# A change to a kernel

A Trainium2 kernel in raw Bass for eight cores. Each change is traced through the code before it is run; then its result is given, and at the end why.

## The inputs

From the reference program:

~~~python
D_MODEL = 1024
BATCH = 1
SEQ = 512
DEPTH = 1
CHUNK = 64
EPS = 1e-6
NEG_INF = -1e30
SSD_EXPAND = 2
D_SSD = SSD_EXPAND * D_MODEL
SSD_HEAD_DIM = 64
SSD_HEADS = D_SSD // SSD_HEAD_DIM
SSD_GROUPS = 4
SSD_STATE = 128
CONV_K = 4
CONV_DIM = D_SSD + 2 * SSD_GROUPS * SSD_STATE
ATTN_HEAD_DIM = 64
ATTN_HEADS = D_MODEL // ATTN_HEAD_DIM
ATTN_KV_HEADS = 4
ROPE_DIM = ATTN_HEAD_DIM // 4
ROPE_THETA = 500000.0
IDX_HEADS = 8
IDX_DIM = 64
DSA_MAX_TOPK = 256
QBLOCK = 128
IN_SIZES = (D_SSD, CONV_DIM, SSD_HEADS,
            ATTN_HEADS * ATTN_HEAD_DIM, ATTN_KV_HEADS * ATTN_HEAD_DIM, ATTN_KV_HEADS * ATTN_HEAD_DIM,
            IDX_HEADS * IDX_DIM, IDX_DIM, IDX_HEADS,
            D_MODEL, D_MODEL)
IN_DIM = sum(IN_SIZES)
PEER_HEADS = 8
PEER_TOPK = 16
N_KEYS = 128
N_EXPERTS = N_KEYS * N_KEYS
PEER_DKEY = 128
PEER_BLOCK = 128
kernel_name = "hybrid_ssd_dsa_peer_adaln_block"
~~~

The reference program's inputs, by name, type and shape, before any split over the cores:

~~~text
x: float32 [1, 512, 1024]
c: float32 [1, 1024]
positions: int32 [1, 512]
w_ada: float32 [1, 1024, 6144]
b_ada: float32 [1, 6144]
g_norm1: float32 [1, 1024]
g_norm2: float32 [1, 1024]
w_in: float32 [1, 1024, 9320]
conv_w: float32 [1, 4, 3072]
conv_b: float32 [1, 3072]
dt_bias: float32 [1, 32]
a_log: float32 [1, 32]
d_skip: float32 [1, 32]
g_ssd: float32 [1, 2048]
q_norm_g: float32 [1, 64]
k_norm_g: float32 [1, 64]
w_ssd_br: float32 [1, 2048, 1024]
w_attn_br: float32 [1, 1024, 1024]
w_out: float32 [1, 1024, 1024]
w_peer_q: float32 [1, 1024, 1024]
peer_subkeys: float32 [1, 8, 2, 128, 64]
peer_u: float32 [1, 16384, 1024]
peer_v: float32 [1, 16384, 1024]
~~~

## The kernel

This version passes the check below. Parts that the changes do not touch are left out, as marked.

~~~python
from contextlib import ExitStack
from itertools import islice
import numpy as np
import concourse.bass as bass
from concourse import mybir
P = 128
CORES = 8
T, D = 512, 1024
OWN = T // CORES
OWN0 = T - OWN
NT, NK = T // P, D // P
EPS = 1e-6
BIG = 1e30
SSD_H, SSD_P, SSD_G, SSD_N = 32, 64, 4, 128
D_SSD = SSD_H * SSD_P
NY = D_SSD // P
GH = SSD_H // SSD_G
NX = (D_SSD + 2 * SSD_G * SSD_N) // P
CONV_K = 4
AH, KVH, DH = 16, 4, 64
HH = AH // 2
IH = 8
# ... lines 23 to 30 left out
CW = 512
# ... lines 32 to 34 left out
THIRD = 2 * D
# ... lines 36 to 42 left out
OWN_PRODUCTS = ("z0", "z1", "gs", "ga")
# ... lines 44 to 48 left out
def unit_names():
    u = []
# ... lines 51 to 61 stand in the diff
    u += [("br_a", j) for j in range(8)] + [("br_s", j) for j in range(16)]
    u += [("out", 4 * n + j) for n, j in OUT_UNITS] + [("pq", j) for j in range(8)]
    return u
SIDE = [("br_a", 7), ("out", OUT_UNITS[0][1]), ("out", OUT_UNITS[1][1])]
ALL_UNITS = unit_names()
UNITS = [u for u in ALL_UNITS if u not in SIDE]
UNIT_AT = {n: i for i, n in enumerate(UNITS)}
VEC_ORDER = {u: i for i, u in enumerate(u for u in UNITS if u[0] == "ada0")}
ROW_ORDER = {u: i for i, u in enumerate(u for u in UNITS if u[0] == "row")}
SPLIT = {u: i for i, u in enumerate(u for u in UNITS if u[0] == "b" or u[0].startswith("xs"))}
KV_ORDER = {u: i for i, u in enumerate(u for u in UNITS if u[0] == "kv")}
PE_UNITS = [u for u in ALL_UNITS if u not in SPLIT and u not in VEC_ORDER and u not in ROW_ORDER and u not in KV_ORDER]
# ... lines 74 to 80 stand in the diff
    def __init__(self, eng, sem):
        self.eng, self.sem, self.n = eng, sem, 0
# ... lines 83 to 86 left out
    def wait(self, behind=0):
        if self.n > behind:
            self.eng.wait_ge(self.sem, self.n - behind)
def build(nc, A):
    F, R, U32, I32 = mybir.dt.float32, mybir.dt.float32r, mybir.dt.uint32, mybir.dt.int32
# ... lines 92 to 94 left out
    def at(name, shape, kb, dt=F):
        return nc.alloc_sbuf_tensor_at(name, shape, dt, offset=BASE + int(kb * KB))
    cpos = [64 * KB]
    def const(name, shape, dt=F):
        n = 4 * int(np.prod(shape[1:]))
        t = nc.alloc_sbuf_tensor_at(name, shape, dt, offset=BASE + cpos[0])
        cpos[0] += (n + 31) // 32 * 32
        assert cpos[0] <= 85 * KB, name
        return t
    hTh, hTl = at("hTh", [P, NK, T], 0, R), at("hTl", [P, NK, T], 16, R)
    ring = at("ring", [P, RING, UW], 32)
    ident, ones, tri, after = const("ident", [P, P]), const("ones", [P, P]), const("tri", [P, P]), const("after", [P, P])
    fold = const("fold", [P, P])
    eps = const("eps", [P, 1])
    iota16 = const("iota16", [P, PK])
    mod, cT = const("mod", [P, NK, 2]), const("cT", [P, NK])
    part, a1 = const("part", [P, 2, 2]), const("a1", [P, NK])
    pack = const("pack", [P, PACK_W])
    field = {n: pack[:, o:o + w] for n, o, w in PACK_AT}
# ... lines 114 to 123 stand in the diff
    side0 = nc.alloc_sbuf_tensor_at("side0", [P, UW], F, offset=BASE + cpos[0])
    dt, ad, w_small = const("dt", [P, NT, SSD_H]), const("ad", [P, NT, SSD_H]), const("w_small", [P, NK, NSMALL])
    sm = const("sm", [P, 96])
    xT = at("xT", [P, NK, T], 85)
    acc = at("acc", [P, 2, AC // 2], 133)
    cTz = at("cTz", [P, NK, 32], 143)
    xsq = at("xsq", [P, NK, T], 101)
    rms = at("rms", [P, 2, T], 149)
    xdec = at("xdec", [P, NT, CW], 85)
    btok = at("btok", [P, NT, SSD_G, SSD_N], 101)
# ... lines 134 to 140 stand in the diff
    st, xsk = at("st", [P, CW], 141), at("xsk", [P, CW], 143)
    mT = at("mT", [P, SSD_H, OWN], 149)
    kk = at("kk", [P, NT, KVH + 1, DH], 157)
    qq = at("qq", [P, HH + IH // 2, DH], 162)
    vt = at("vt", [P, NT, KVH * DH], 165)
# ... lines 146 to 155 left out
    ctok = at("ctok", [P, CW], 192)
    cacC = at("cacC", [P, SSD_G, OWN], 190)
# ... lines 158 to 160 left out
    hsq = at("hsq", [P, NT * KVH + HH, DH], 196)
    rot = at("rot", [P, 4, 32, ROT], 202)
    spl = at("spl", [P, 4, P], 141)
    rl = at("rl", [P, 4, T], 149)
    sco, work = at("sco", [P, T], 196), at("work", [P, T], 198)
# ... lines 166 to 172 stand in the diff
    x1, h2h, h2T = at("x1", [P, CW], 165), at("h2h", [P, CW], 167), at("h2T", [P, 4, P], 169)
    x1sq = at("x1sq", [P, CW], 171)
    subk = at("subk", [P, PH, NKEYS], 149)
    pq, pqT = at("pq", [P, CW], 171), at("pqT", [P, QH, P], 173)
# ... lines 177 to 190 left out
    rows = [at(f"row{i}", [P, D], kb) for i, kb in enumerate(row_kb)]
    NB, OVER_RING = len(row_kb), len(row_kb) - RING
    ctx = ExitStack()
    with ctx:
        bank = [ctx.enter_context(nc.psum_tensor(f"bank{i}", [P, 512], F)) for i in range(8)]
# ... lines 196 to 200 left out
        first_in, small_in = sem("first_in"), sem("small_in")
# ... lines 202 to 205 left out
        kv_hi, kv_lo = sem("kv_hi"), sem("kv_lo")
        late_in, row_mm, row_out, row_added = sem("late_in"), sem("row_mm"), sem("row_out"), sem("row_added")
        row_scaled, h_hi = sem("row_scaled"), sem("h_hi")
        h_lo, w_hi, w_lo = sem("h_lo"), sem("w_hi"), sem("w_lo")
        sq_done, sq_pair, ssq_done, mean_done = sem("sq_done"), sem("sq_pair"), sem("ssq_done"), sem("mean_done")
        root_done, h_ready = sem("root_done"), sem("h_ready")
        kv_done, kv_out, small_done, small_out = sem("kv_done"), sem("kv_out"), sem("small_done"), sem("small_out")
        qi_done, qi_out, q_done, q_out = sem("qi_done"), sem("qi_out"), sem("q_done"), sem("q_out")
        rope_arg, rope_done, k_ready, q_ready = sem("rope_arg"), sem("rope_done"), sem("k_ready"), sem("q_ready")
        sp_dve, sp_act, ad_done = sem("sp_dve"), sem("sp_act"), sem("ad_done")
        c_done, c_first, c_conv, c_ready = sem("c_done"), sem("c_first"), sem("c_conv"), sem("c_ready")
        tile_done, tile_first, conv_done, silu_done = sem("tile_done"), sem("tile_first"), sem("conv_done"), sem("silu_done")
        suf_done, suf_exp, seg_done, seg_exp = sem("suf_done"), sem("suf_exp"), sem("seg_done"), sem("seg_exp")
        cb_done, m_done, w_done = sem("cb_done"), sem("m_done"), sem("w_done")
        tp_done, tp_out = sem("tp_done"), sem("tp_out")
# ... lines 221 to 232 left out
        sc_done, sc_out = sem("sc_done"), sem("sc_out")
        idx_ready, side_in, gexp_done, dot_done = sem("idx_ready"), sem("side_in"), sem("gexp_done"), sem("dot_done")
# ... lines 235 to 241 stand in the diff
            product_done[name] = (own_done, b + 1)
        def unit(u):
            return side[SIDE.index(u)][:] if u in SIDE else ring[:, UNIT_AT[u] % RING]
        def wait_unit(eng, u):
            if u in SIDE:
                eng.wait_ge(side_in, 16 * len(SIDE))
                return
            i = UNIT_AT[u]
            eng.wait_ge(unit_in[i % RING], 16 * (i // RING + 1))
        def lo_hi(t, h):
            return t[64 * h:64 * h + 64]
        @block.sync
        def _(sp):
            sp.dma_start(cT[:], A["cT"]).then_inc(c_in, 16)
            def load(i):
                if i >= RING:
                    old = UNITS[i - RING]
                    if old in VEC_ORDER:
                        sp.wait_ge(ada_used, VEC_ORDER[old] + 1)
                    elif old in ROW_ORDER:
                        sp.wait_ge(row_added, ROW_ORDER[old] + 1)
                    elif old in KV_ORDER:
                        sp.wait_ge(kv_lo, KV_ORDER[old] + 1)
                    elif old in SPLIT:
                        sp.wait_ge(w_lo, SPLIT[old] + 1)
                    elif old in PE_ORDER:
                        sp.wait_ge(unit_used, PE_ORDER[old] + 1)
                    else:
                        sp.wait_ge(*product_done[old[0]])
                sp.dma_start(ring[:, i % RING], A["units"][i]).then_inc(unit_in[i % RING], 16)
            x3 = A["xT"].rearrange("p (k t) -> p k t", k=NK)
            for k in range(0, NK, 2):
                sp.dma_start(xT[:, k:k + 2], x3[:, k:k + 2]).then_inc(x_in[k // 2], 16)
# ... lines 275 to 299 stand in the diff
                    sp.wait_ge(cb_done, 1)
                    sp.wait_ge(w_done, 1)
                    for n, u in enumerate(SIDE):
                        sp.dma_start(side[n][:], A["side"][n]).then_inc(side_in, 16)
                if UNITS[i] == ("pq", 0):
                    sp.wait_ge(y_out, SSD_G)
                    sp.dma_start(subk[:], A["subkeys"].rearrange("p (h n) -> p h n", n=NKEYS)).then_inc(subk_in, 16)
                load(i)
            sp.wait_ge(out_made, 1)
            sp.dma_start(A["out"], outh[:]).then_inc(out_done, 16)
            sp.wait_ge(out_done, 16)
        @block.gpsimd
        def _(pool):
# ... lines 313 to 328 left out
            pool.sem_inc(consts_made, 1)
            def low_part(u):
                m = SPLIT[u]
                pool.wait_ge(w_hi, m + 1)
                pool.tensor_tensor(wlo[m % 2][:], unit(u), whi[:, m % 2].bitcast(F), ALU.subtract).then_inc(w_lo, 1)
            for u in UNITS:
                if u in SPLIT:
                    low_part(u)
                elif u in ROW_ORDER:
                    row, k = u[1] // NK, u[1] % NK
                    if k == 0:
# ... lines 340 to 344 left out
                        pool.tensor_scalar(ada[:], unit(u), cT[:, 0:1], 0.0, ALU.mult, ALU.add).then_inc(row_added, 1)
                    else:
                        pool.wait_ge(row_scaled, ROW_ORDER[u] - row)
                        pool.wait_ge(row_added, ROW_ORDER[u])
                        pool.tensor_tensor(ada[:], ada[:], unit(u), ALU.add).then_inc(row_added, 1)
# ... lines 350 to 365 left out
        def _(act):
            step = Steps(act, act_step)
            act.wait_ge(c_in, 16)
            act.activation(cT[:], cT[:], ACT.Silu).then_inc(cond_done, 1)
            for k in range(NK):
                if k % 2 == 0:
                    act.wait_ge(x_in[k // 2], 16)
                act.activation(xsq[:, k], xT[:, k], ACT.Square).then_inc(sq_done, 1)
# ... lines 374 to 376 left out
            act.activation(rms[:, 0], bank[7][:], ACT.Sqrt, scale=1.0 / D, bias=eps[:]).then_inc(root_done, 1)
            def high_part(u):
                m = SPLIT[u]
                wait_unit(act, u)
                if m >= 2:
                    act.wait_ge(tile_done, m - 1)
                elif m:
                    act.wait_ge(kv_done, NK // 2 - 1 + NT)
                else:
                    act.wait_ge(kv_done, NK // 2 - 1)
                act.activation(whi[:, m % 2], unit(u), ACT.Copy).then_inc(w_hi, 1)
            tile_unit = list(SPLIT)
            def kv_high(j):
                wait_unit(act, ("kv", j))
                if j >= 2:
                    act.wait_ge(kv_done, j - 1)
                act.activation(whi[:, j % 2], unit(("kv", j)), ACT.Copy).then_inc(kv_hi, 1)
            for n in range(NK // 2):
                act.wait_ge(ada_used, 4 * n + 4)
                act.activation(acc[:, n % 2], bank[5 + n % 2][:, 0:AC // 2], ACT.Copy).then_inc(ada_out, 1)
                act.wait_ge(mod_out, n + 1)
                for k in (2 * n, 2 * n + 1):
                    act.activation(xT[:, k], xT[:, k], ACT.Copy, scale=a1[:, k:k + 1]).then_inc(x_scaled, 1)
                if n == 0:
                    kv_high(0)
                for k in (2 * n, 2 * n + 1):
                    act.wait_ge(h_ready, k + 1)
                    act.activation(hTh[:, k], xT[:, k], ACT.Copy).then_inc(h_hi, 1)
# ... lines 405 to 423 stand in the diff
            act.wait_ge(sp_dve, 1)
            act.activation(spl[:, 0], spl[:, 1], ACT.Exp, scale=-1.0).then_inc(sp_act, 1)
# ... lines 426 to 444 stand in the diff
                if n >= 2:
                    act.wait_ge(silu_done, n - 1)
                act.activation(cacc[:, n % 2], bank[n % 2][:], ACT.Identity, scale=convw[:, m, 3:4],
                               bias=convb[:, m:m + 1]).then_inc(tile_first, 1)
                if 0 < n < len(tile_unit) - 2:
                    high_part(tile_unit[n + 2])
            def silu(n):
                act.wait_ge(conv_done, n + 1)
                if n >= 6:
                    act.wait_ge(xt_done, n - 5)
                act.activation(bT[:, n] if n < 4 else xsl[:, n % 2], cacc[:, n % 2], ACT.Silu).then_inc(silu_done, 1)
            tp_dst = [kT[:, 0], kT[:, 1], kiT[:], qT[:].rearrange("p j c -> p (j c)"), qiT[:].rearrange("p j c -> p (j c)")]
            tp_dst += [btok[:, k].rearrange("p g n -> p (g n)") for k in range(NT)]
            def tp_evac(n):
# ... lines 459 to 477 stand in the diff
                if j % NK:
                    wait_unit(act, ("row", j))
                    act.activation(unit(("row", j)), unit(("row", j)), ACT.Copy, scale=cT[:, j % NK:j % NK + 1]).then_inc(row_scaled, 1)
# ... lines 481 to 484 left out
            for h in range(2):
                act.activation(lo_hi(eacs, h), lo_hi(bank[3], h)[:, 96 + 16 * h:112 + 16 * h], ACT.Exp).then_inc(suf_exp, 1)
# ... lines 487 to 491 left out
            def state_copy(g):
# ... lines 493 to 495 left out
                act.activation(st[:], bank[5][:], ACT.Copy).then_inc(st_out, 1)
            def y_square(g):
# ... lines 498 to 501 left out
                act.activation(ysq[p0], y[p0, CW * (g % 2):CW * (g % 2) + CW], ACT.Square,
                               accum_out=sm[p0, 64 + g:65 + g]).then_inc(ysq_done, 1)
            def y_sqrt(g):
                p0 = slice(64 * (g // 2), 64 * (g // 2) + 64)
                act.wait_ge(ysq_done, g + 1)
                act.activation(sm[p0, 72 + g:73 + g], sm[p0, 64 + g:65 + g], ACT.Sqrt, scale=1.0 / CW, bias=eps[p0]).then_inc(root_done, 1)
            def y_transposed(g):
                act.wait_ge(yt_done, g + 1)
                act.activation(yT[:, 4 * g:4 * g + 4].rearrange("p j t -> p (j t)"), bank[6][:, 0:256], ACT.Copy).then_inc(yt_out, 1)
# ... lines 511 to 514 left out
            for t in range(NY):
                a = t - ATTN0
                if 0 <= a < HH:
# ... lines 518 to 520 left out
                    act.activation(pexp[:, a % 2], pm[:, a % 2], ACT.Exp, bias=sm[:, 16 + a:17 + a],
                                   accum_out=sm[:, 24 + a:25 + a]).then_inc(exp_done, 1)
                if a == HH + 1:
                    act.wait_ge(quarters_done, 1)
                    act.activation(attnT[:].rearrange("p j c -> p (j c)"), bank[4][:], ACT.Copy).then_inc(quarters_out, 1)
# ... lines 526 to 589 left out
            for s in range(SLOTS):
# ... lines 591 to 594 left out
                act.activation(place[:, s % 8], fold[:, 0:OWN], ACT.Copy, scale=coef[:, s:s + 1]).then_inc(placed, 1)
        @block.vector
        def _(dve):
            step = Steps(dve, dve_step)
            def do(ins):
                step(ins)
                step.wait()
            def normalise(k):
                step(dve.tensor_tensor(xT[:, k], xT[:, k], rms[:, 1], ALU.mult))
            def kv_low(j):
                dve.wait_ge(kv_hi, j + 1)
                dve.tensor_tensor(wlo[j % 2][:], unit(("kv", j)), whi[:, j % 2].bitcast(F), ALU.subtract).then_inc(kv_lo, 1)
            def h_tiles(n):
# ... lines 608 to 613 left out
                dve.sem_inc(mod_out, 1)
                for k in (2 * n, 2 * n + 1):
                    dve.wait_ge(x_scaled, k + 1)
                    dve.scalar_tensor_tensor(xT[:, k], mask[:], mod[:, k, 0:1], xT[:, k], ALU.mult, ALU.add).then_inc(h_ready, 1)
                if n == 0:
                    kv_low(0)
                for k in (2 * n, 2 * n + 1):
                    dve.wait_ge(h_hi, k + 1)
                    dve.tensor_tensor(hTl[:, k], xT[:, k], hTh[:, k].bitcast(F), ALU.subtract).then_inc(h_lo, 1)
            do(dve.memset(cTz[:], 0.0))
            dve.wait_ge(cond_done, 1)
            dve.tensor_copy(cTz[:, :, 0:1], cT[:].unsqueeze(2)).then_inc(cond_done, 1)
            for k in range(0, NK, 2):
                dve.wait_ge(sq_done, k + 2)
                dve.tensor_tensor(xsq[:, k], xsq[:, k], xsq[:, k + 1], ALU.add).then_inc(sq_pair, 1)
            dve.wait_ge(root_done, 1)
# ... lines 630 to 636 stand in the diff
                    normalise(2 * n + 2)
                    normalise(2 * n + 3)
                    kv_low(n + 1)
            do(dve.tensor_copy(posf[:], posi[:]))
# ... lines 641 to 655 left out
            dve.sem_inc(rope_arg, 2)
            NKH = NT * KVH
            def head_norm(blocks, c0, n, gain):
                for x3, c in blocks:
                    m = x3.shape[1]
                    step(dve.tensor_tensor(hsq[:, c:c + m], x3, x3, ALU.mult))
                step.wait()
                do(dve.tensor_reduce(sm[:, c0:c0 + n], hsq[:, c0:c0 + n], AX.X, ALU.add))
                do(dve.tensor_scalar(sm[:, c0:c0 + n], sm[:, c0:c0 + n], 1.0 / DH, EPS, ALU.mult, ALU.add))
                dve.sem_inc(mean_done, 1)
                dve.wait_ge(root_done, 2 if c0 == 0 else 3)
                do(dve.reciprocal(sm[:, c0:c0 + n], sm[:, 32 + c0:32 + c0 + n]))
                for x3, c in blocks:
                    m = x3.shape[1]
                    step(dve.tensor_tensor(x3, x3, sm[:, c:c + m].unsqueeze(2).to_broadcast([P, m, DH]), ALU.mult))
                step.wait()
                for x3, c in blocks:
                    step(dve.tensor_tensor(x3, x3, gain[:].unsqueeze(1).to_broadcast([P, x3.shape[1], DH]), ALU.mult))
                step.wait()
            def rope(blocks):
                for x3, t, r0 in blocks:
                    n = x3.shape[1]
                    cs, sn = (tab[:, t].unsqueeze(1).to_broadcast([P, n, ROT]) for tab in (cosT, sinT))
                    t1, t2 = x3[:, :, 0:ROT], x3[:, :, ROT:2 * ROT]
                    for k, (x, tab) in enumerate(((t1, cs), (t2, sn), (t2, cs), (t1, sn))):
                        step(dve.tensor_tensor(rot[:, k, r0:r0 + n], x, tab, ALU.mult))
                step.wait()
                for x3, t, r0 in blocks:
                    n = x3.shape[1]
                    step(dve.tensor_tensor(x3[:, :, 0:ROT], rot[:, 0, r0:r0 + n], rot[:, 1, r0:r0 + n], ALU.subtract))
                    step(dve.tensor_tensor(x3[:, :, ROT:2 * ROT], rot[:, 2, r0:r0 + n], rot[:, 3, r0:r0 + n], ALU.add))
                step.wait()
            dve.wait_ge(kv_out, 2 * NT)
            head_norm([(kk[:, t, 0:KVH], KVH * t) for t in range(NT)], 0, NKH, kg)
            dve.wait_ge(rope_done, 2)
            dve.wait_ge(small_out, 2)
            rope([(kk[:, t], t, (KVH + 1) * t) for t in range(NT)])
            dve.sem_inc(k_ready, 1)
# ... lines 694 to 701 left out
            dve.sem_inc(sp_dve, 1)
# ... lines 703 to 710 left out
            do(dve.scalar_tensor_tensor(ad[:], dt[:], -1.0, alog[:].unsqueeze(1).to_broadcast([P, NT, SSD_H]), ALU.mult, ALU.mult))
            step(dve.tensor_copy(adz[:, 0:NT - 1], ad[:, 0:NT - 1]))
            do(dve.tensor_copy(adz[0:64, NT - 1], ad[0:64, NT - 1]))
# ... lines 714 to 734 stand in the diff
                for k in range(1, CONV_K):
                    ins = dve.scalar_tensor_tensor(cacc[:, n % 2, k:], bank[n % 2][:, 0:T - k], convw[:, m, 3 - k:4 - k],
                                                   cacc[:, n % 2, k:], ALU.mult, ALU.add)
                    if k < CONV_K - 1:
                        do(ins)
                    else:
                        ins.then_inc(conv_done, 1)
            def index_scores():
# ... lines 743 to 749 left out
                dve.sem_inc(ixs_done, 1)
            def index_mask():
                dve.wait_ge(fold_done, 1)
                do(dve.tensor_tensor(sco[:], bank[6][:], mask[:], ALU.mult))
                dve.sem_inc(ixm_done, 1)
# ... lines 755 to 762 left out
            def select():
# ... lines 764 to 770 left out
                do(dve.tensor_scalar(eqm[:], mask[:], -1.0, BIG, ALU.add, ALU.mult))
                do(dve.tensor_tensor(mb[:], mb[:], eqm[:], ALU.min))
            def mod_row(row, b, n):
# ... lines 774 to 781 stand in the diff
            conv(3)
# ... lines 783 to 788 left out
            dve.sem_inc(w_done, 1)
            def own_pairs():
# ... lines 791 to 793 left out
                for g in range(SSD_G):
                    dve.wait_ge(seg_exp, g + 1)
                    m8 = mT[64:128, GH * g:GH * g + GH]
                    dve.tensor_tensor(m8, m8, cbm[64:128, g].unsqueeze(1).to_broadcast([64, GH, OWN]), ALU.mult).then_inc(m_done, 1)
            def state_in(n):
# ... lines 799 to 812 left out
                dve.sem_inc(xt_out, 1)
# ... lines 814 to 816 left out
            def y_in(g):
                p0, c, _ = group(g)
# ... lines 819 to 823 left out
                dve.sem_inc(y_out, 1)
                dve.wait_ge(own_out, q + 1)
                dve.tensor_tensor(y[p0, c], y[p0, c], z[p0, c], ALU.mult).then_inc(yz_done, 1)
            def y_norm(g):
                p0, c, (ss, ms, rt, rs) = group(g)
                dve.wait_ge(root_done, g + 4)
# ... lines 830 to 959 left out
        def _(pe):
# ... lines 961 to 970 left out
            def free(name, j, ins):
                ins.then_inc(product_done[name][0] if LAST[name] == (name, j) else unit_used, 1)
            def pair(name, j, units, lhs, b, width=CW):
                wait_unit(pe, (name, j))
                n = UW // (2 * width)
                w = unit((name, j)).rearrange("p (k h c) -> p k h c", k=n, h=2)
                for a in range(n):
                    k = n * (j % units) + a
                    for h in range(2):
                        ins = pe.matmul(lo_hi(b, h)[:, 0:width], lhs(k), w[:, a, h], start=(k == 0), stop=(k == n * units - 1))
                free(name, j, ins)
            own = lambda k: xT[:, k, OWN0:T]
            def ada_unit(n, i):
                wait_unit(pe, ("ada0", 4 * n + i))
                w = unit(("ada0", 4 * n + i)).rearrange("p (f k c) -> p f k c", f=2, k=2)
                for f in range(2):
# ... lines 987 to 990 left out
            def ada_group(n):
                if n >= 2:
                    pe.wait_ge(mod_out, n - 1)
                for i in range(4):
                    ada_unit(n, i)
            def mod_cols(n):
                pe.wait_ge(ada_out, n + 1)
# ... lines 998 to 1027 stand in the diff
                pair("qi", j, 4, own, bank[5], 256)
            pe.wait_ge(small_in, 16)
            for t in range(NT):
                for k in range(NK):
                    ins = pe.matmul(bank[4][:, 96 * t:96 * t + 96], xT[:, k, t * P:(t + 1) * P], w_small[:, k, 0:96],
                                    start=(k == 0), stop=(k == NK - 1))
            for h in range(2):
                for k in range(NK):
# ... lines 1036 to 1052 stand in the diff
                if n == 0:
                    pe.wait_ge(h_lo, NK)
                pe.wait_ge(w_lo, n + 1)
                hi, lo = (w.rearrange("p (k c) -> p k c", k=NK) for w in (whi[:, n % 2], wlo[n % 2][:]))
                for k in range(NK):
                    for i, (w, a) in enumerate(((hi, hTh), (hi, hTl), (lo, hTh))):
                        ins = pe.matmul(bank[n % 2][:], w[:, k], a[:, k], start=(k == 0 and i == 0), stop=(k == NK - 1 and i == 2))
                ins.then_inc(tile_done, 1)
            def prep_t(n):
                o = bank[TP_BANK[n]]
                if n == 2:
                    for t in range(NT):
                        for e in range(2):
                            ins = pe.matmul(lo_hi(o, e)[:, t * P:(t + 1) * P], kk[:, t, KVH], ident[:], start=True, stop=True)
                elif n < 5:
                    for i in range((4, 4, 0, 4, 2)[n]):
                        src = kk[:, i, 2 * n:2 * n + 2] if n < 2 else qq[:, 2 * i:2 * i + 2] if n == 3 else qq[:, HH + 2 * i:HH + 2 * i + 2]
                        ins = pe.transpose(o[:, i * P:(i + 1) * P], src.rearrange("p h d -> p (h d)"), ident[:])
                else:
                    pe.wait_ge(seg_exp, n - 4)
                    for g in range(SSD_G):
# ... lines 1074 to 1105 stand in the diff
                          start=(u == 0), stop=(u == NT - 1))
            for h in range(2):
                ins = pe.matmul(lo_hi(bank[3], h)[:, 0:P], tri[64:128, 64:128], ad[64:128].rearrange("p t h -> p (t h)"),
# ... lines 1109 to 1124 left out
            def state(g):
# ... lines 1126 to 1128 left out
                else:
                    pe.wait_ge(tp_out, 9)
# ... lines 1131 to 1154 left out
            def scores(n):
                if n:
                    pe.wait_ge(pt_out, n)
                else:
                    pe.wait_ge(tp_out, 9)
# ... lines 1160 to 1168 left out
            def values(n):
                pe.wait_ge(pt_out, n + 1)
                e, j = n % 2, n // 2
                for h in range(2):
                    o = lo_hi(bank[7], h)[:, (4 * e + j) * DH:(4 * e + j + 1) * DH]
                    kv = 2 * h + e
# ... lines 1175 to 1184 left out
            for t in range(NY):
# ... lines 1186 to 1204 left out
                    x_t(t - 1)
                if t >= 7 and t % 4 == 3:
                    y_t((t - 7) // 4)
                if t and t % 4 == 0:
                    pe.wait_ge(own_out, t // 4)
                if t == 0:
                    pe.wait_ge(h_hi, NK + 1)
                for j in (2 * (t % 4), 2 * (t % 4) + 1):
                    pair(OWN_PRODUCTS[t // 4], j, 8, lambda k: own_h[:, k], bank[3])
                if t in ROW_TILES:
                    if t == ROW_TILES[0]:
                        pe.wait_ge(tp_out, 9)
                    else:
                        pe.wait_ge(yt_out, t // 4 - 1)
                    mod_row(ROW_TILES.index(t), 6)
                if 0 <= a < HH:
# ... lines 1221 to 1257 left out
            pe.matmul(bank[3][:, 0:1], fold[:], sm[:, 81:82], start=False, stop=True).then_inc(ss2_done, 1)
# ... lines 1259 to 1309 left out
def lay_out(inp):
    a = {k: np.asarray(v) for k, v in inp.items()}
    col = lambda v: np.ascontiguousarray(v.reshape(-1, P).T)
# ... lines 1313 to 1315 left out
    def tiles(w):
        return [w[:, P * j:P * j + P].reshape(NK, P, P).transpose(1, 0, 2).reshape(P, UW) for j in range(4)]
    def pair(lo, hi):
        width = lo.shape[1]
        n = UW // (2 * width)
        w = np.stack([lo, hi], axis=1)
        return [w[n * P * j:n * P * (j + 1)].reshape(n, P, 2, width).transpose(1, 0, 2, 3).reshape(P, UW)
                for j in range(w.shape[0] // (n * P))]
# ... lines 1324 to 1329 left out
    parts = {"kv": block(cols(C_K)), "qi": halves(cols(C_QI)), "q": halves(wq), "c": block(cols(C_C)), "b": tiles(cols(C_B)),
             "gs": halves(cols(C_G, D)), "ga": halves(cols(C_G + D, D)), "br_s": halves(a["w_ssd_br"][0]),
             "br_a": halves(a["w_attn_br"][0]), "out": [u for i in range(2) for u in pair(*(a["w_out"][0][:, c + 256 * i:c + 256 * i + 256] for c in (0, CW)))]}
# ... lines 1333 to 1336 left out
    for i in range(2):
        parts[f"z{i}"] = pair(cols(C_Z + CW * i), cols(C_Z + D + CW * i))
    w_ada = a["w_ada"][0]
    first = w_ada[:, :THIRD].reshape(4, 2, P, 2, NK // 2, 2, P).transpose(4, 0, 2, 1, 5, 3, 6)
# ... lines 1341 to 1354 stand in the diff
        "U": a["peer_u"][0], "V": a["peer_v"][0],
    }
    shared = {k: np.ascontiguousarray(v) for k, v in shared.items()}
    x, pos = a["x"][0], a["positions"][0]
    maps = []
    for c in range(CORES):
        n = OWN * (c + 1)
        window = np.zeros((T, D), x.dtype)
        window[T - n:] = x[:n]
        at = np.zeros(T, pos.dtype)
        at[T - n:] = pos[:n]
        inside = np.zeros((1, T), np.float32)
# ... lines 1367 to 1376 stand in the diff
    from concourse.bass_utils import run_bass_kernel_spmd
    maps = lay_out(inputs)
    nc = bacc.Bacc("TRN2", target_bir_lowering=False, num_devices=CORES)
    aps = {n: nc.dram_tensor(n, v.shape, mybir.dt.from_np(v.dtype), kind="ExternalInput").ap() for n, v in maps[0].items()}
# ... lines 1381 to 1385 left out
~~~

## The check

Each version is built for the chip and then run in the instruction-level simulator with its race detector on. The run must end, and the outputs must be finite and agree with the reference within bounds. A version can fail by a data race, a semaphore race, a deadlock, NaN or inf, wrong values, a read of memory that it has not written, or a refusal by the build. The simulator fills memory that was never written with NaN and refuses most reads of bytes that still belong to an earlier tile.

## Change 1, to the kernel above

~~~diff
--- before.py
+++ after.py
@@ -51,11 +51,9 @@
     for k in range(NK // 2):
         u += [("kv", k)] * (k > 0) + [("ada0", 4 * k + i) for i in range(4)] + [("kv", k)] * (k == 0)
     rows = iter([("row", j) for j in range(4 * NK)])
-    u += [("qi", j) for j in range(4)]
-    u += [("q", j) for j in range(8)] + [("c", j) for j in range(4)]
     tiles = iter([("b", j) for j in range(4)] + [(f"xs{b}", j) for b in range(SSD_G) for j in range(4)])
-    u += [next(tiles), next(tiles)]
-    u += [next(tiles), next(tiles), next(tiles), next(rows), next(tiles), next(rows)]
+    u += [("qi", j) for j in range(4)] + [next(tiles)] + [("q", j) for j in range(4)] + [next(tiles)] + [("q", j) for j in range(4, 8)]
+    u += [("c", 0), ("c", 1), next(tiles), ("c", 2), ("c", 3), next(tiles), next(tiles), next(rows), next(tiles), next(rows)]
     for t in range(NY):
         own = OWN_PRODUCTS[t // 4]
         u += list(islice(tiles, 1)) + [(own, 2 * (t % 4)), (own, 2 * (t % 4) + 1)] + list(islice(rows, 2))
@@ -74,7 +72,7 @@
 LAST = {u[0]: u for u in PE_UNITS}
 PE_ORDER = {u: i for i, u in enumerate(u for u in PE_UNITS if LAST[u[0]] != u)}
 PACK = (("b_ada", 2 * NK), ("g1", NK), ("conv_w", NX * CONV_K), ("conv_b", NX), ("dt_bias", SSD_H), ("a_log", SSD_H),
-        ("d_skip", SSD_H), ("q_g", DH), ("k_g", DH), ("mask_t", NT), ("pos", NT + 1))
+        ("d_skip", SSD_H), ("q_g", DH), ("k_g", DH), ("mask_t", NT), ("pos", NT + 1), ("mask", T))
 PACK_AT = [(n, sum(w for _, w in PACK[:i]), w) for i, (n, w) in enumerate(PACK)]
 PACK_W = sum(w for _, w in PACK)
 class Steps:
@@ -114,10 +112,10 @@
     bada, g1 = field["b_ada"].rearrange("p (k i) -> p k i", i=2), field["g1"]
     convw, convb = field["conv_w"].rearrange("p (m k) -> p m k", k=CONV_K), field["conv_b"]
     dtb, alog, dskip, qg, kg = (field[n] for n in ("dt_bias", "a_log", "d_skip", "q_g", "k_g"))
-    maskt, posi = field["mask_t"], field["pos"].bitcast(I32)
+    maskt, mask, posi = field["mask_t"], field["mask"], field["pos"].bitcast(I32)
     gssd = const("gssd", [P, D_SSD // 2])
     posf = const("posf", [P, NT + 1])
-    mask, own_h = const("mask", [P, T]), const("own_h", [P, NK, OWN])
+    own_h = const("own_h", [P, NK, OWN])
     cosT, sinT = const("cosT", [P, NT + 1, ROT]), const("sinT", [P, NT + 1, ROT])
     wS, eacs = const("wS", [P, NT, SSD_H]), const("eacs", [P, SSD_H // 2])
     wi = const("wi", [P, IH // 2])
@@ -134,7 +132,8 @@
     bT = at("bT", [P, SSD_G, T], 109)
     cacc, xsl = at("cacc", [P, 2, T], 93), at("xsl", [P, 2, T], 97)
     yT = at("yT", [P, NY, OWN], 125)
-    gt1, sh2 = at("gt1", [P, CW], 129), at("sh2", [P, CW], 131)
+    rows1 = at("rows1", [P, 2, CW], 129)
+    gt1, sh2 = rows1[:, 0], rows1[:, 1]
     whi = at("whi", [P, 2, UW], 117, R)
     wlo = [at("wlo0", [P, UW], 137, R), at("wlo1", [P, UW], 145, R)]
     ada = at("ada", [P, UW], 133)
@@ -166,7 +165,8 @@
     selm, eqm, cum = at("selm", [P, T], 200), at("eqm", [P, T], 202), at("cum", [P, T], 204)
     pm, pexp, pts = at("pm", [P, 2, T], 196), at("pexp", [P, 2, T], 200), at("pts", [P, 2, NT, P], 109)
     ytmp, ysq = at("ytmp", [P, CW], 204), at("ysq", [P, CW], 204)
-    sc2, gt2, g2, xh = (at(n, [P, CW], 157 + 2 * i) for i, n in enumerate(("sc2", "gt2", "g2", "xh")))
+    rows2 = at("rows2", [P, 4, CW], 157)
+    sc2, gt2, g2, xh = (rows2[:, i] for i in range(4))
     attnT = at("attnT", [P, 4, P], 194)
     side = [at("side1", [P, UW], 175), side0, at("side2", [P, UW], 113)]
     mg, mgt, mgT = at("mg", [P, CW], 173), at("mgt", [P, CW], 175), at("mgT", [P, 4, P], 178)
@@ -235,7 +235,7 @@
         gelu_done, coef_done = sem("gelu_done"), sem("coef_done")
         placed, row_used, out_made, out_done = sem("placed"), sem("row_used"), sem("out_made"), sem("out_done")
         block = ctx.enter_context(nc.Block())
-        N_FIRST, N_LATE = 2, 13
+        N_LATE = 3
         product_done = {"qi": (qi_done, 1), "q": (q_done, 1), "c": (c_done, 1),
                         "br_s": (brs_done, 1), "br_a": (bra_done, 1), "out": (o_done, 1)}
         for b, name in enumerate(OWN_PRODUCTS):
@@ -275,25 +275,16 @@
             for i in range(4):
                 load(i)
             sp.dma_start(pack[:], A["pack"]).then_inc(first_in, 16)
-            sp.dma_start(mask[:], A["mask"].partition_broadcast(P)).then_inc(first_in, 16)
-            early = UNIT_AT["kv", 3] + 1
+            early = UNIT_AT["ada0", 2 * NK - 1] + 1
             for i in range(4, early):
                 load(i)
             sp.dma_start(w_small[:], A["w_small"].rearrange("p (k c) -> p k c", k=NK)).then_inc(small_in, 16)
-            def half_rows(t, n, r, done):
-                for h in range(2):
-                    sp.dma_start(lo_hi(t, h), A[n][2 * r + h:2 * r + h + 1, :].partition_broadcast(64)).then_inc(done, 16)
             for i in range(early, len(UNITS)):
-                if UNITS[i] == ("c", 0):
-                    half_rows(gssd, "g_ssd", 0, late_in)
-                    half_rows(gt1, "b_rows", 0, late_in)
-                    half_rows(sh2, "b_rows", 1, late_in)
-                if UNITS[i] == ("xs1", 1):
+                if UNITS[i] == ("z0", 0):
                     sp.wait_ge(tp_out, 5)
-                    half_rows(sc2, "b_rows", 2, late_in)
-                    half_rows(gt2, "b_rows", 3, late_in)
-                    half_rows(g2, "g2", 0, late_in)
-                    sp.dma_start(xh[:], A["xh"]).then_inc(late_in, 16)
+                    sp.dma_start(gssd[:], A["g_ssd"]).then_inc(late_in, 16)
+                    sp.dma_start(rows1[:], A["rows1"].rearrange("p (r c) -> p r c", r=2)).then_inc(late_in, 16)
+                    sp.dma_start(rows2[:], A["rows2"].rearrange("p (r c) -> p r c", r=4)).then_inc(late_in, 16)
                 if UNITS[i] == ("xs2", 0):
                     sp.wait_ge(tp_out, 9)
                     sp.wait_ge(ix_done, 4)
@@ -405,19 +396,21 @@
                 if n + 1 < NK // 2:
                     kv_high(n + 1)
             act.activation(own_h[:], xT[:, :, OWN0:], ACT.Copy).then_inc(h_hi, 1)
-            act.wait_ge(rope_arg, 2)
-            act.activation(cosT[:], cosT[:], ACT.Sin).then_inc(rope_done, 1)
-            act.activation(sinT[:], sinT[:], ACT.Sin).then_inc(rope_done, 1)
+            high_part(tile_unit[0])
             for t in range(NT):
                 act.wait_ge(kv_done, NK // 2 + t)
                 act.activation(kk[:, t, 0:KVH].rearrange("p h d -> p (h d)"), bank[t][:, 0:256], ACT.Copy).then_inc(kv_out, 1)
                 act.activation(vt[:, t], bank[t][:, 256:512], ACT.Copy).then_inc(kv_out, 1)
+            high_part(tile_unit[1])
+            act.wait_ge(rope_arg, 2)
+            act.activation(cosT[:], cosT[:], ACT.Sin).then_inc(rope_done, 1)
+            act.activation(sinT[:], sinT[:], ACT.Sin).then_inc(rope_done, 1)
+            act.wait_ge(mean_done, 1)
+            act.activation(sm[:, 32:48], sm[:, 0:16], ACT.Sqrt).then_inc(root_done, 1)
             sm4 = bank[4][:, 0:NT * 96].rearrange("p (t c) -> p t c", t=NT)
             act.wait_ge(small_done, 1)
+            act.activation(kk[:, :, KVH], sm4[:, :, SSD_H:96], ACT.Copy).then_inc(small_out, 1)
             act.activation(dt[:], sm4[:, :, 0:SSD_H], ACT.Copy).then_inc(small_out, 1)
-            act.activation(kk[:, :, KVH], sm4[:, :, SSD_H:96], ACT.Copy).then_inc(small_out, 1)
-            act.wait_ge(mean_done, 1)
-            act.activation(sm[:, 32:48], sm[:, 0:16], ACT.Sqrt).then_inc(root_done, 1)
             act.wait_ge(qi_done, 1)
             act.activation(qq[:, HH:].rearrange("p h d -> p (h d)"), bank[5][:, 0:256], ACT.Copy).then_inc(qi_out, 1)
             act.activation(wi[:], bank[5][:, 256:260], ACT.Copy, scale=float(IH ** -0.5)).then_inc(qi_out, 1)
@@ -426,19 +419,6 @@
             act.activation(alog[:], alog[:], ACT.Exp).then_inc(sp_act, 1)
             act.wait_ge(sp_dve, 2)
             act.activation(spl[:, 2], spl[:, 2], ACT.Ln).then_inc(sp_act, 1)
-            act.wait_ge(q_done, 1)
-            act.activation(qq[:, 0:HH].rearrange("p h d -> p (h d)"), bank[6][:], ACT.Copy).then_inc(q_out, 1)
-            act.wait_ge(c_done, 1)
-            act.activation(ctok[:], bank[1][:], ACT.Copy).then_inc(c_first, 1)
-            act.wait_ge(mean_done, 2)
-            act.activation(sm[:, 48:56], sm[:, 16:24], ACT.Sqrt).then_inc(root_done, 1)
-            high_part(tile_unit[0])
-            high_part(tile_unit[1])
-            act.wait_ge(c_done, 2)
-            for f in range(SSD_G):
-                m = NX - SSD_G + f
-                act.activation(cacC[:, f], bank[7][:, f * P + 64:f * P + P], ACT.Identity, scale=convw[:, m, 3:4],
-                               bias=convb[:, m:m + 1]).then_inc(c_first, 1)
             def first_tap(n):
                 m = NY + n if n < 4 else n - 4
                 act.wait_ge(tile_done, n + 1)
@@ -459,19 +439,32 @@
                 act.wait_ge(tp_done, n + 1)
                 w = 256 if n == 4 else 512
                 act.activation(tp_dst[n], bank[TP_BANK[n]][:, 0:w], ACT.Copy).then_inc(tp_out, 1)
+            first_tap(0)
+            high_part(tile_unit[2])
             for n in range(3):
                 tp_evac(n)
+            act.wait_ge(q_done, 1)
+            act.activation(qq[:, 0:HH].rearrange("p h d -> p (h d)"), bank[6][:], ACT.Copy).then_inc(q_out, 1)
+            act.wait_ge(mean_done, 2)
+            act.activation(sm[:, 48:56], sm[:, 16:24], ACT.Sqrt).then_inc(root_done, 1)
+            first_tap(1)
+            act.wait_ge(c_done, 1)
+            act.activation(ctok[:], bank[3][:], ACT.Copy).then_inc(c_first, 1)
+            tp_evac(3)
+            tp_evac(4)
+            act.wait_ge(c_done, 2)
+            for f in range(SSD_G):
+                m = NX - SSD_G + f
+                act.activation(cacC[:, f], bank[7][:, f * P + 64:f * P + P], ACT.Identity, scale=convw[:, m, 3:4],
+                               bias=convb[:, m:m + 1]).then_inc(c_first, 1)
+            silu(0)
+            silu(1)
             act.wait_ge(c_conv, SSD_G)
             act.activation(cC[:], cacC[:], ACT.Silu).then_inc(c_ready, 1)
-            first_tap(0)
-            tp_evac(3)
-            tp_evac(4)
-            high_part(tile_unit[2])
-            silu(0)
             for n in range(4):
                 act.wait_ge(ix_done, n + 1)
                 act.activation(rl[:, n], bank[2 + n][:], ACT.Relu, scale=DH ** -0.5).then_inc(rl_done, 1)
-            for n in range(1, 4):
+            for n in range(2, 4):
                 first_tap(n)
                 silu(n)
             def scaled_row(j):
@@ -630,7 +623,7 @@
             do(dve.reciprocal(rms[:, 1], rms[:, 0]))
             normalise(0)
             normalise(1)
-            dve.wait_ge(first_in, 16 * N_FIRST)
+            dve.wait_ge(first_in, 16)
             for n in range(NK // 2):
                 h_tiles(n)
                 if n + 1 < NK // 2:
@@ -714,21 +707,6 @@
             dve.sem_inc(ad_done, 1)
             dve.tensor_tensor(rr[64:128], tri[64:128, 64:128].unsqueeze(1).to_broadcast([64, SSD_H, OWN]),
                               ad[64:128, 3].unsqueeze(2).to_broadcast([64, SSD_H, OWN]), ALU.mult).then_inc(ad_done, 1)
-            dve.wait_ge(q_out, 1)
-            head_norm([(qq[:, 0:HH], NKH)], NKH, HH, qg)
-            dve.wait_ge(qi_out, 2)
-            rope([(qq[:], NT, (KVH + 1) * NT)])
-            dve.sem_inc(q_ready, 1)
-            for f in range(SSD_G):
-                m = NX - SSD_G + f
-                dve.wait_ge(c_first, 1 + SSD_G)
-                for k in range(1, CONV_K):
-                    ins = dve.scalar_tensor_tensor(cacC[:, f], bank[7][:, f * P + 64 - k:f * P + P - k],
-                                                   convw[:, m, 3 - k:4 - k], cacC[:, f], ALU.mult, ALU.add)
-                    if k < CONV_K - 1:
-                        do(ins)
-                    else:
-                        ins.then_inc(c_conv, 1)
             def conv(n):
                 m = NY + n if n < 4 else n - 4
                 dve.wait_ge(tile_first, n + 1)
@@ -774,8 +752,23 @@
                 dve.wait_ge(row_mm, n)
                 dve.tensor_tensor(row[:], bank[b][:], row[:], ALU.add).then_inc(row_out, 1)
             conv(0)
+            dve.wait_ge(q_out, 1)
+            head_norm([(qq[:, 0:HH], NKH)], NKH, HH, qg)
+            dve.wait_ge(qi_out, 2)
+            rope([(qq[:], NT, (KVH + 1) * NT)])
+            dve.sem_inc(q_ready, 1)
+            conv(1)
+            for f in range(SSD_G):
+                m = NX - SSD_G + f
+                dve.wait_ge(c_first, 1 + SSD_G)
+                for k in range(1, CONV_K):
+                    ins = dve.scalar_tensor_tensor(cacC[:, f], bank[7][:, f * P + 64 - k:f * P + P - k],
+                                                   convw[:, m, 3 - k:4 - k], cacC[:, f], ALU.mult, ALU.add)
+                    if k < CONV_K - 1:
+                        do(ins)
+                    else:
+                        ins.then_inc(c_conv, 1)
             index_scores()
-            conv(1)
             conv(2)
             index_mask()
             top_rounds(0, 2)
@@ -998,30 +991,39 @@
                 for i in range(2):
                     ins = pe.transpose(bank[5 + n % 2][:, AC // 2 + i * P:AC // 2 + i * P + P], acc[:, n % 2, i * P:i * P + P], ident[:])
                 ins.then_inc(mod_mm, 1)
-            def kv(k, ts):
+            def kv(k, passes):
                 j = k // 2
                 hi, lo = (w.rearrange("p (k c) -> p k c", k=2)[:, k % 2] for w in (whi[:, j % 2], wlo[j % 2][:]))
-                pe.wait_ge(h_lo, k + 1)
-                pe.wait_ge(kv_lo, j + 1)
-                for t in ts:
-                    c = slice(t * P, t * P + P)
-                    for i, (a, w) in enumerate(((hTh, hi), (hTh, lo), (hTl, hi))):
-                        ins = pe.matmul(bank[t][:], a[:, k, c], w, start=(k == 0 and i == 0), stop=(k == NK - 1 and i == 2))
-                    if k == NK - 1:
-                        ins.then_inc(kv_done, 1)
+                pe.wait_ge(kv_hi, j + 1)
+                pe.wait_ge(h_hi, k + 1)
+                for i in passes:
+                    a, w = ((hTh, hi), (hTh, lo), (hTl, hi))[i]
+                    if i == 2:
+                        pe.wait_ge(h_lo, k + 1)
+                    elif i == 1:
+                        pe.wait_ge(kv_lo, j + 1)
+                    for t in range(NT):
+                        ins = pe.matmul(bank[t][:], a[:, k, t * P:(t + 1) * P], w, start=(k == 0 and i == 0), stop=(k == NK - 1 and i == 2))
+                        if k == NK - 1 and i == 2:
+                            ins.then_inc(kv_done, 1)
                 return ins
             pe.wait_ge(cond_done, 2)
             ada_group(0)
             mod_cols(0)
-            for n in range(NK // 2):
-                kv(2 * n, range(NT))
+            kv(0, range(3))
+            ada_group(1)
+            kv(1, (0,))
+            mod_cols(1)
+            kv(1, (1, 2)).then_inc(kv_done, 1)
+            for n in range(1, NK // 2):
                 if n + 1 < NK // 2:
                     ada_group(n + 1)
-                ins = kv(2 * n + 1, (0, 1))
+                kv(2 * n, (0,))
                 if n + 1 < NK // 2:
                     mod_cols(n + 1)
-                ins = kv(2 * n + 1, (2, 3))
-                if n < NK // 2 - 1:
+                kv(2 * n, (1, 2))
+                ins = kv(2 * n + 1, range(3))
+                if n + 1 < NK // 2:
                     ins.then_inc(kv_done, 1)
             pe.wait_ge(mod_out, NK // 2)
             for j in range(4):
@@ -1036,17 +1038,6 @@
                     ins = pe.matmul(lo_hi(bank[5], h)[:, 256:260], own(k), w_small[:, k, 96 + 4 * h:100 + 4 * h],
                                     start=(k == 0), stop=(k == NK - 1))
             ins.then_inc(small_done, 1)
-            for j in range(8):
-                pair("q", j, 8, own, bank[6])
-            pe.wait_ge(root_done, 1)
-            pe.wait_ge(kv_out, 4)
-            for j in range(NK // 2):
-                wait_unit(pe, ("c", j))
-                w = unit(("c", j)).rearrange("p (k c) -> p k c", k=2)
-                for a in range(2):
-                    k = 2 * j + a
-                    ins = pe.matmul(bank[1][:], xT[:, k, T - P:T], w[:, a], start=(k == 0), stop=(k == NK - 1))
-                free("c", j, ins)
             def tile(n):
                 if n >= 2:
                     pe.wait_ge(conv_done, n - 1)
@@ -1074,32 +1065,43 @@
                         ins = pe.transpose(o[:, g * P:(g + 1) * P], bT[:, g, (n - 5) * P:(n - 4) * P], ident[:])
                 ins.then_inc(tp_done, 1)
             pe.wait_ge(kv_out, 2 * NT)
+            tile(0)
             pe.wait_ge(small_out, 2)
             pe.wait_ge(k_ready, 1)
             for n in range(3):
                 prep_t(n)
+            for j in range(8):
+                pair("q", j, 8, own, bank[6])
+            tile(1)
+            pe.wait_ge(tp_out, 2)
+            for j in range(NK // 2):
+                wait_unit(pe, ("c", j))
+                w = unit(("c", j)).rearrange("p (k c) -> p k c", k=2)
+                for a in range(2):
+                    k = 2 * j + a
+                    ins = pe.matmul(bank[3][:], xT[:, k, T - P:T], w[:, a], start=(k == 0), stop=(k == NK - 1))
+                free("c", j, ins)
+            pe.wait_ge(q_ready, 1)
+            pe.wait_ge(qi_out, 2)
+            prep_t(3)
+            prep_t(4)
+            pe.wait_ge(root_done, 1)
             pe.wait_ge(c_first, 1)
             for f in range(SSD_G):
                 ins = pe.transpose(bank[7][:, f * P:(f + 1) * P], ctok[:, f * P:(f + 1) * P], ident[:])
             ins.then_inc(c_done, 1)
-            tile(0)
-            pe.wait_ge(q_ready, 1)
-            pe.wait_ge(qi_out, 2)
-            prep_t(3)
-            prep_t(4)
+            tile(2)
             pe.wait_ge(tp_out, 5)
             for n in range(4):
                 e = slice(64 * (n % 2), 64 * (n % 2) + 64)
                 for h in range(2):
                     ins = pe.matmul(lo_hi(bank[2 + n], h), qiT[e, n // 2, 64 * h:64 * h + 64], kiT[e], start=True, stop=True)
                 ins.then_inc(ix_done, 1)
-            tile(1)
+            tile(3)
             pe.wait_ge(c_conv, SSD_G)
             pe.wait_ge(rl_done, 4)
-            tile(2)
             pe.wait_ge(ixs_done, 1)
             pe.matmul(bank[6][:], fold[:], sco[:], start=True, stop=True).then_inc(fold_done, 1)
-            tile(3)
             pe.wait_ge(ad_done, 1)
             for u in range(NT):
                 pe.matmul(bank[2][:, 0:P], (ones if u else after)[:], adz[:, u:u + NT].rearrange("p t h -> p (t h)"),
@@ -1341,14 +1343,15 @@
     parts["ada0"] = [first[n, i].reshape(P, UW) for n in range(NK // 2) for i in range(4)]
     parts["row"] = [w_ada[P * k:P * k + P, THIRD + UW * i:THIRD + UW * i + UW] for i in range(4) for k in range(NK)]
     small = np.concatenate([cols(C_DT, SSD_H), cols(C_KI, DH), cols(C_WI, IH)], axis=1)
+    by_half = lambda v: np.repeat(v.reshape(2, -1), OWN, axis=0)
+    b_rows = a["b_ada"][0, THIRD:].reshape(4, D)
     wide = lambda v: np.broadcast_to(v.reshape(1, -1), (P, v.size))
     packed = {
         "b_ada": a["b_ada"][0, :THIRD].reshape(2, NK, P).transpose(2, 1, 0).reshape(P, 2 * NK), "g1": col(a["g_norm1"][0]),
         "conv_w": a["conv_w"][0].reshape(CONV_K, NX, P).transpose(2, 1, 0).reshape(P, NX * CONV_K), "conv_b": col(a["conv_b"][0]),
         "dt_bias": wide(a["dt_bias"]), "a_log": wide(a["a_log"]), "d_skip": wide(a["d_skip"]), "q_g": wide(a["q_norm_g"]), "k_g": wide(a["k_norm_g"])}
     shared = {
-        "cT": col(a["c"][0]), "b_rows": a["b_ada"][0, THIRD:].reshape(8, CW), "g2": a["g_norm2"].reshape(2, CW),
-        "g_ssd": a["g_ssd"].reshape(2, D_SSD // 2),
+        "cT": col(a["c"][0]), "g_ssd": by_half(a["g_ssd"]), "rows1": np.concatenate([by_half(b_rows[i]) for i in (0, 1)], axis=1),
         "w_small": small.reshape(NK, P, NSMALL).transpose(1, 0, 2).reshape(P, NK * NSMALL),
         "units": np.stack([parts[n][j] for n, j in UNITS]), "side": np.stack([parts[n][j] for n, j in SIDE]),
         "subkeys": a["peer_subkeys"][0].transpose(1, 3, 0, 2).reshape(P, PH * NKEYS),
@@ -1367,10 +1370,10 @@
         inside[:, T - n:] = 1
         own = np.concatenate([at[OWN0:], at[OWN0:]])
         half = x[n - OWN:n].reshape(OWN, 2, CW).transpose(1, 0, 2).reshape(P, CW)
-        maps.append({**shared, "xh": np.ascontiguousarray(half), "xT": np.ascontiguousarray(window.T.reshape(NK, P, T).transpose(1, 0, 2).reshape(P, NK * T)),
-                     "pack": np.ascontiguousarray(np.concatenate([packed[n] if n in packed else col(inside[0]) if n == "mask_t" else
-                                                                  np.concatenate([col(at), own[:, None]], axis=1).view(np.float32) for n, _ in PACK], axis=1)),
-                     "mask": inside})
+        late = np.concatenate([by_half(b_rows[2]), by_half(b_rows[3]), by_half(a["g_norm2"]), half], axis=1)
+        maps.append({**shared, "rows2": np.ascontiguousarray(late), "xT": np.ascontiguousarray(window.T.reshape(NK, P, T).transpose(1, 0, 2).reshape(P, NK * T)),
+                     "pack": np.ascontiguousarray(np.concatenate([packed[n] if n in packed else col(inside[0]) if n == "mask_t" else wide(inside) if n == "mask" else
+                                                                  np.concatenate([col(at), own[:, None]], axis=1).view(np.float32) for n, _ in PACK], axis=1))})
     return maps
 def kernel(**inputs):
     import concourse.bacc as bacc
~~~

### Trace

1. The hunks in order.
 - `unit_names`: reorders q, c and b units, so it changes ring slots.
 - PACK: gains `mask` (T floats).
 - consts: `mask` becomes a field of `pack`, and its own const is dropped.
 - `rows1` at 129 holds `gt1` and `sh2`.
 - `rows2` at 157 holds `sc2`, `gt2`, `g2` and `xh`.
 - `N_LATE` goes from 13 to 3, and `N_FIRST` is gone.
 - sync: three late DMAs at ("z0", 0), and `early` ends at the last ada0 unit.
 - ACT: `high_part(0)` and `high_part(1)` move up and the rope sines move down. The two `small_out` copies swap. `first_tap(0)`, `first_tap(1)`, the q and c evacuations and the `tp_evac` calls are reordered, and c leaves bank 3.
 - DVE: `first_in` becomes 16. The q norm and rope move behind `conv(0)`, and the c conv moves behind `conv(1)`.
 - PE: `kv` is split by passes. `tile(0)` precedes the q products, `tile(1)` precedes the c product, and c goes to bank 3.
 - host: `g_ssd`, `rows1`, `rows2` and `mask` are laid out in advance.

2. Is the pack sound? `pack` grows by 512 floats and the const `mask` of 512 floats goes, so the const total is unchanged apart from 32-byte rounding. `wide(inside)` gives [P, 512], the width of the field. One DMA of `pack` gives `first_in` 16, and `dve.wait_ge(first_in, 16)` needs exactly that. This closes.

3. Do the row DMAs match in shape? `by_half(v)` reshapes to (2, n/2) and repeats each half 64 times, so it has 128 rows. `rows1` is 2 x 512 wide and `rows2` is 4 x 512. Partitions 0-63 get the first half, as the former `half_rows` gave. Three increments of 16 agree with `N_LATE = 3`. The waits that use `N_LATE` are left out.
 `rows2` covers 157-165, over `kk` (157-162) and part of `qq` (162-165). Its DMA follows `sp.wait_ge(tp_out, 5)`, and evacuation 4 comes after the PE reads of both. That is the gate the old `xs1` block had.

4. The kv passes. `kv_done` takes one increment from `kv(1, (1, 2)).then_inc`, then one each for n = 1 and n = 2, which makes 3. With k = 7, pass 2 adds one per t, which makes 7. `kv_high(2)` waits for 1, which is after unit 0's last read. `kv_high(3)` waits for 2. `high_part(0)` waits for 3, after unit 2's reads of `whi[:, 0]`, and `high_part(1)` waits for 7.
 Accumulation: bank t is opened by k = 0, i = 0 and ended by k = 7, i = 2, with one group per bank. Pass 0 of k reads hTh and hi behind `h_hi >= k+1` and `kv_hi >= j+1`. Pass 1 waits for `kv_lo`, and pass 2 waits for `h_lo`. The reads are covered.

5. Does the new unit order deadlock? The ring is 32 KB from 32 to 64 and a unit is 4 KB (`whi` spans 117-125), so RING is taken as 8. Counting from qi0 = 0: b0 = 4, q0-q3 = 5-8, b1 = 9, q4-q7 = 10-13, c0 = 14, c1 = 15, b2 = 16, c2 = 17, c3 = 18, b3 = 19.
 - b1 replaces qi1, which PE frees without ACT's later work.
 - Unit 12 replaces b0 and needs `w_lo` 1, which needs only `high_part(0)`.
 - b2 replaces q3. ACT blocks in `high_part(2)` before any `tp_evac`, while PE reaches q3 after `tile(0)`, `small_out` 2, `k_ready` and `prep_t(0..2)`. None of these waits on `tp_out` in the printed lines.
 - c2 replaces b1 (`w_lo` 2), and b3 replaces q5, which is past by then.

 No cycle appears.

6. Can ACT reach the K root in time? The K `head_norm` waits for `kv_out` 8, then increments `mean_done`. ACT waits for it after the sines and raises `root_done` to 2. The rope waits for `small_out` 2, which comes afterwards on ACT. The order is consistent.

7. `first_tap(0)` now runs much earlier. Which bytes does it write? `act.activation(cacc[:, n % 2], bank[n % 2][:], ...)` with `cacc = at("cacc", [P, 2, T], 93)`. One row of T floats is 2 KB, so `cacc[:, 0]` is 93-95 and `cacc[:, 1]` is 95-97. `xT = at("xT", [P, NK, T], 85)` puts `xT[:, k]` at 85 + 2k, so `xT[:, 4]` is 93-95 and `xT[:, 5]` is 95-97. The accumulators lie on slices 4 and 5 of `xT`, and the diff leaves both addresses alone. Is `xT` dead when they are written?

8. Readers of `xT` on PE after `tile(0)`: `for j in range(8): pair("q", j, 8, own, bank[6])`, where `own = lambda k: xT[:, k, OWN0:T]`. With 8 units of one k each, j = 4 reads `xT[:, 4, 448:512]`. Then c does `pe.matmul(bank[3][:], xT[:, k, T - P:T], w[:, a], ...)`, where j = 2 reads k = 4 and 5. Before the change both products preceded `first_tap(0)`: ACT waited for `q_done`, `c_done` and `c_conv` first. Those waits now stand behind it.

9. Does anything order the write behind these reads? On ACT, `first_tap(0)` needs `act.wait_ge(tile_done, n + 1)` = 1, and the steps before it need `sp_dve` 2, `small_done` and `qi_done`. `tile_done` 1 comes from `tile(0)`, which PE issues before q. Its in-order completion covers the qi and small reads but not q. No wait names `q_done` before `first_tap(0)`. `wait_unit` on b2 comes after `first_tap(0)`, so it cannot help either.

10. Does the opposite order hold, with PE waiting for the write? Before q, PE waits for `kv_out` 8, `w_lo` 1, `small_out` 2 and `k_ready` 1. All of these arise from ACT or DVE work ahead of `first_tap(0)`. Unit loads for q0-q4 depend on qi units being freed, not on ACT's tap. So q unit 4's read of 93-95 and ACT's write of the same bytes are unordered.
 `conv(0)` on DVE waits only for `tile_first` 1 and also writes `cacc[:, 0, k:]`, columns 448-511 included. It is equally unordered with q.

11. The c product. PE waits for `tp_out` 2, which ACT raises after `first_tap(0)`, so c with k = 4 reads conv data in place of h on every schedule. `conv(0)`'s later taps can still be in flight then. `first_tap(1)` writes `xT[:, 5]` after `q_done` and `tile_done` 2, beside c's read of k = 5. PE then issues c with no wait on it, so that pair is unordered too.

12. Remaining places. `silu(0)` writes `bT` at 109-111, where xsq is dead. `xsl` at 97 is written only later. Bank 3 for c: `vt`/`kk` evacuated it (`kv_out` 8), and `tp_out` 2 covers two transposes. TP_BANK is not printed. `tile(2)` waits for `conv_done` 1 and `tile(3)` for 2, and both convs precede `index_scores`.

13. Weighing. The SBUF overlap of `cacc` and `xT` is certain from printed addresses. The q reads against ACT and DVE writes have no ordering, and the race detector should meet that first. The c product's read of overwritten `xT[:, 4]` would follow on every schedule, but it comes later in the program. The forecast is a data race on `xT[:, 4]`.

Verdict before the run: it fails with a data race (chance of passing: 4 in 100).

### Result

The version failed with a data race.

~~~text
RaceCondition: Single-core race (core 0)
WRITE(cacc_85) without proper synchronization with prior op READ(xT_77) which is PE instruction #285, but this WRITE is only synchronized with PE instructions through #260.
Prior Instruction I-3388 :  PE Matmult wait:S[unit_in6]>=64 out=[dt.float32@bank6_set:[[512, 64], [1, 512]]] in=[dt.float32@ring_51_set+6144:[[8192, 128], [1, 512]], dt.float32@xT_77_set+2496:[[4096, 128], [1, 64]]] start_tensor_calc=False stop_tensor_calc=False tile_size=(128, 64) tile_position=(0, 0) 
Current Instruction I-1284 : ACT Activation wait:S[tile_done]>=1 out=[dt.float32@cacc_85_set:[[1024, 128], [1, 512]]] in=[dt.float32@bank0_set:[[512, 128], [1, 512]], dt.float32@pack_63_set+136:[[889, 128], [1, 1]], dt.float32@pack_63_set+91:[[889, 128], [1, 1]], 0] func=ActivationFunctionType.Identity  update:S[tile_first]++1
~~~

## Trying a fix

Steps 7 to 11 found this fault. The WRITE of `cacc_85` is `first_tap(0)` behind `tile_done` 1; the READ of `xT_77`, PE #285, is a q product into bank 6. A repair must keep taps 0 and 1 off `xT`. `rows1` at 129-133 fits, if its DMA waits for `silu_done` 2.

~~~diff
--- before.py
+++ after.py
@@ -135,4 +135,6 @@
     rows1 = at("rows1", [P, 2, CW], 129)
     gt1, sh2 = rows1[:, 0], rows1[:, 1]
+    def conv_acc(n):
+        return rows1 if n < 2 else cacc
     whi = at("whi", [P, 2, UW], 117, R)
     wlo = [at("wlo0", [P, UW], 137, R), at("wlo1", [P, UW], 145, R)]
@@ -283,4 +285,5 @@
                 if UNITS[i] == ("z0", 0):
                     sp.wait_ge(tp_out, 5)
+                    sp.wait_ge(silu_done, 2)
                     sp.dma_start(gssd[:], A["g_ssd"]).then_inc(late_in, 16)
                     sp.dma_start(rows1[:], A["rows1"].rearrange("p (r c) -> p r c", r=2)).then_inc(late_in, 16)
@@ -425,5 +428,5 @@
                 if n >= 2:
                     act.wait_ge(silu_done, n - 1)
-                act.activation(cacc[:, n % 2], bank[n % 2][:], ACT.Identity, scale=convw[:, m, 3:4],
+                act.activation(conv_acc(n)[:, n % 2], bank[n % 2][:], ACT.Identity, scale=convw[:, m, 3:4],
                                bias=convb[:, m:m + 1]).then_inc(tile_first, 1)
                 if 0 < n < len(tile_unit) - 2:
@@ -433,5 +436,5 @@
                 if n >= 6:
                     act.wait_ge(xt_done, n - 5)
-                act.activation(bT[:, n] if n < 4 else xsl[:, n % 2], cacc[:, n % 2], ACT.Silu).then_inc(silu_done, 1)
+                act.activation(bT[:, n] if n < 4 else xsl[:, n % 2], conv_acc(n)[:, n % 2], ACT.Silu).then_inc(silu_done, 1)
             tp_dst = [kT[:, 0], kT[:, 1], kiT[:], qT[:].rearrange("p j c -> p (j c)"), qiT[:].rearrange("p j c -> p (j c)")]
             tp_dst += [btok[:, k].rearrange("p g n -> p (g n)") for k in range(NT)]
@@ -712,6 +715,6 @@
                 dve.wait_ge(tile_first, n + 1)
                 for k in range(1, CONV_K):
-                    ins = dve.scalar_tensor_tensor(cacc[:, n % 2, k:], bank[n % 2][:, 0:T - k], convw[:, m, 3 - k:4 - k],
-                                                   cacc[:, n % 2, k:], ALU.mult, ALU.add)
+                    ins = dve.scalar_tensor_tensor(conv_acc(n)[:, n % 2, k:], bank[n % 2][:, 0:T - k], convw[:, m, 3 - k:4 - k],
+                                                   conv_acc(n)[:, n % 2, k:], ALU.mult, ALU.add)
                     if k < CONV_K - 1:
                         do(ins)
~~~

Tiles 0 and 1 accumulate outside `xT`; tile 2 first writes `cacc` after ACT has waited for `c_done` 1, behind every q and c read. The `silu_done` 2 wait stops the sync queue at ("z0", 0), yet everything both silus need is loaded earlier, so no cycle appears. Bytes 129-133 were already loadable at ("c", 0) before the change. A left-out tensor there, or `TP_BANK` clashing with c in bank 3, remains the main risk. Chance of passing: 77 in 100.

The patched version passed the check.

The run confirms that taps 0 and 1 on `rows1` pass with the row DMA held back; the patched version was not run on a chip. The patch cures the fault: those taps leave `xT`. The try says that a repair must keep them off `xT`, which is too strict: putting both taps back behind the waits for `q_done` and `c_done`, as in the passing kernel, would also order the writes, but would undo the early taps. It gives up some early loading: all three late DMAs, and every load queued behind them, now wait for `silu_done` 2, though only `rows1` needs it. No run tested that wait alone. That 129-133 is free at this point rests partly on left-out lines.

## Why change 1 failed

Accesses by different engines to the same bytes under two names have no order beyond the waits that the engines carry. The rule comes from the code's addresses and waits, and the message confirms it. In the passing kernel ACT's waits for `q_done`, both counts of `c_done` and `c_conv` stood ahead of `first_tap(0)`.

A chip would be harmed too (not run). The Trainium skill says engines synchronize only through semaphores, and the c product waits for `tp_out` 2, raised after `first_tap(0)`, so it always reads overwritten `xT[:, 4]`.

The trace in hindsight. The trace's forecast was right. Steps 7 to 10 decided it: the overlap of `cacc` with slices 4 and 5, the q read at k = 4, and `tile_done` 1 as the latest PE work that the tap waits for.

Step 10 is false where it says "Unit loads for q0-q4 depend on qi units being freed": q0, q1 and q2 take the slots of the last three ada0 units, q3 takes that of qi0 and q4 that of qi2. Step 10 also credits `w_lo` 1 to ACT or DVE work; the GpSimd `low_part` raises it, behind ACT's `high_part(0)`, which is ahead of `first_tap(0)`. Step 3 is false where it says `rows2` covers only part of `qq`: `qq` is 12 rows of 64 floats, 3 KB, so 162-165 is all of it, and the gate on `tp_out` 5 still stands. The finding stands.

The message's ring row of 8192 floats confirms RING = 8 in step 5. Steps 3 and 12 rested partly on left-out lines, the uses of `N_LATE` and `TP_BANK`. The second fault, c reading conv data in `xT`, is gone from the patched version too: c still reads `xT`, but tile 2 is the first to write `cacc`, after ACT's wait for `c_done` 1. Its pass also settles step 5's deadlock doubt.

To carry over. When a product is moved behind work whose result lands in an aliased buffer, convert the `at` offsets to slices, list every later reader of the old name, and check that the waits ahead of the write, directly or through other engines' waits, cover those reads.
